# A change to a kernel

A Trainium2 kernel in Tile. Each change is traced through the code before it is run; then its result is given, and at the end why.

## The inputs

From the reference program:

~~~python
D_MODEL = 1024
BATCH = 1
SEQ = 512
DEPTH = 2
N_MIXERS = 2
N_CONV = (DEPTH + 1) // 2
N_ATTN = DEPTH // 2
CONV_WIDTH = 31
N_HEADS = 8
HEAD_DIM = D_MODEL // (2 * N_HEADS)
V_DIM = 2 * HEAD_DIM
Q_BLOCK = 128
NUM_BUCKETS = 32
MAX_EXACT = NUM_BUCKETS // 2
MAX_DISTANCE = 128
D_FF = int(math.ceil(8 * D_MODEL / 3 / 256) * 256)
PLE_DIM = 256
EPS = 1e-6
kernel_name = "hybrid_conformer_diffattn_trunk"
_drawn_inputs = setup_inputs
def setup_inputs(seed: int = 0) -> dict:
    key = jax.random.key(seed)
    ks = iter(jax.random.split(key, 64))
    f32 = jnp.float32
    def nrm(shape, scale):
        return jax.random.normal(next(ks), shape, f32) * scale
    def gain(shape):
        return 1.0 + nrm(shape, 0.05)
    D = D_MODEL
    return {
        "x": nrm((BATCH, SEQ, D), 1.0),
        "p": nrm((DEPTH, BATCH, SEQ, PLE_DIM), 1.0),
        "conv_norm_g": gain((N_CONV, D)),
        "conv_w_pw1": nrm((N_CONV, D, 2 * D), D ** -0.5),
        "conv_b_pw1": nrm((N_CONV, 2 * D), 0.02),
        "conv_dw_w": nrm((N_CONV, CONV_WIDTH, D), CONV_WIDTH ** -0.5),
        "conv_dw_b": nrm((N_CONV, D), 0.02),
        "conv_ln_g": gain((N_CONV, D)),
        "conv_ln_b": nrm((N_CONV, D), 0.02),
        "conv_w_pw2": nrm((N_CONV, D, D), D ** -0.5),
        "conv_b_pw2": nrm((N_CONV, D), 0.02),
        "attn_norm_g": gain((N_ATTN, D)),
        "attn_w_qkv": nrm((N_ATTN, D, 3 * D), D ** -0.5),
        "attn_q_norm_g": gain((N_ATTN, HEAD_DIM)),
        "attn_k_norm_g": gain((N_ATTN, HEAD_DIM)),
        "attn_lambda_q1": nrm((N_ATTN, HEAD_DIM), 0.1),
        "attn_lambda_k1": nrm((N_ATTN, HEAD_DIM), 0.1),
        "attn_lambda_q2": nrm((N_ATTN, HEAD_DIM), 0.1),
        "attn_lambda_k2": nrm((N_ATTN, HEAD_DIM), 0.1),
        "attn_sub_norm_g": gain((N_ATTN, V_DIM)),
        "attn_w_o": nrm((N_ATTN, D, D), D ** -0.5),
        "rel_bias": nrm((NUM_BUCKETS, N_HEADS), 0.5),
        "ffn_norm_g": gain((DEPTH, D)),
        "ffn_w_gate": nrm((DEPTH, D, D_FF), D ** -0.5),
        "ffn_w_up": nrm((DEPTH, D, D_FF), D ** -0.5),
        "ffn_w_down": nrm((DEPTH, D_FF, D), D_FF ** -0.5),
        "ple_norm_g": gain((DEPTH, D)),
        "ple_w_gate": nrm((DEPTH, D, D), D ** -0.5),
        "ple_w_proj": nrm((DEPTH, PLE_DIM, D), PLE_DIM ** -0.5),
    }
def setup_inputs(seed=0):
    import zlib
    import numpy as np
    out = dict(_drawn_inputs(seed))
    spreads = {}
    factors = {'conv_b_pw1': 3.077,
     'conv_ln_b': 3.371,
     'attn_q_norm_g': 3.123,
     'attn_k_norm_g': 3.233,
     'attn_lambda_k1': 2.939,
     'attn_lambda_k2': 4.573,
     'attn_sub_norm_g': 2.749,
     'ple_norm_g': 5.69}
    for name, (base, spread) in spreads.items():
        noise = np.random.default_rng([zlib.crc32(name.encode()), seed]).standard_normal(out[name].shape)
        drawn = base * np.exp(spread * noise) if base else spread * noise
        out[name] = __import__('jax').numpy.asarray(drawn.astype(out[name].dtype))
    for name, factor in factors.items():
        out[name] = (out[name] * factor).astype(out[name].dtype)
    return out
~~~

## The kernel

This version passes the check below.

~~~python
import math
from functools import partial
from contextlib import ExitStack, nullcontext
import numpy as np
import concourse.bass as bass
import concourse.tile as tile
from concourse import mybir
from concourse._compat import with_exitstack
from concourse.masks import make_identity
F32 = mybir.dt.float32
F32R = mybir.dt.float32r
AF = mybir.ActivationFunctionType
ALU = mybir.AluOpType
AX = mybir.AxisListType
PSUM = bass.MemoryType.PSUM
DRAM = bass.MemoryType.DRAM
P = 128
S = 512
D = 1024
NC = D // P
NH = 8
DH = 64
KW = 31
DFF = 2816
FC = DFF // P
PARTS = [(0, 8), (8, 8), (16, 6)]
EPS = 1e-6
LAMBDA_INIT = 0.8 - 0.6 * math.exp(-0.3 * 1)
NEG = -1.0e30
RW = 640
VEC = {}
_at = 0
for _n, _c in (
    ("conv_g", 8), ("b_pw1", 16), ("dw_b", 8), ("ln_g", 8), ("ln_b", 8), ("b_pw2", 8),
    ("attn_g", 8), ("ffn_g0", 8), ("ffn_g1", 8), ("ple_g0", 8), ("ple_g1", 8),
    ("sub_g", 1), ("q_g", 1), ("k_g", 1),
):
    VEC[_n] = (_at, _c)
    _at += _c
NV = _at
SHIFT = 1
WARM = 9
ALONE = (7,)
CUTS = 2
PE_TAPS = (0, 0, 0, 0, 0, 0, 0, 8)
POOL_TAPS = (10, 0, 11, 0, 11, 0, 0, 8)
PHASED = (1, 3, 5, 6)
NPH = 4
FG = P // NPH
LAGS = (KW + NPH - 2) // NPH + 1
LEAD = LAGS - 1
TAPS = []
for _c in range(NC):
    if _c in PHASED:
        TAPS += [(_c, g, m) for g in range(NPH) for m in (0, 4)] + [(_c, None, LAGS - 1)]
    else:
        TAPS += [(_c, j) for j in range(0, PE_TAPS[_c], 4)]
KDUP = "G"
HALVES = slice(0, DH), slice(DH, P)
LT = 2
LA = 3
SQ_ACT = True
PACK = True
E1 = True
GLO = 1
H2 = S // 2
LATE = {1: [(f"A{i}", 1, 2) for i in (0, 1, 2, 3)], 6: [(f"A{i}", 1, 2) for i in (4, 5, 6, 7)], 7: [(f"A{i}", 1, 2) for i in (8, 9, 10, 11)]}
WT = [("wth", 2, 2), ("wth", 2, 2), ("wtl", 2, 2), ("wtl", 2, 2)]
SPACE = (
    ({3: [("C0", 2, 4)] * 2, 4: [("C1", 2, 4)] * 2, 2: [("C2", 2, 4)] * 2, 5: WT, **LATE}, "C5", ("C3", "C3")),
    ({3: [("C0", 2, 4)] * 2, 4: [("C1", 2, 4)] * 2, 2: [(f"D{i}", 1, 2) for i in (0, 1, 4, 5)], 5: WT, **LATE}, "C5", ("C2", "C3")),
)
PLAIN = ((0, 0), (0, 1))
QKV = (("q", 0, (0, 0, 0, 0)), ("v", 0, (0, 1, 1, 0)), ("q", 1, (1, 1, 2, 2)), ("q", 2, (0, 1, 2, 0)), ("v", 1, (1, 2, 2, 2)), ("q", 3, (0, 2, 0, 1)))
@with_exitstack
def trunk(ctx, tc, xT, pT, wts, diag, dww, vec, rel, onehot, lamv, out):
    nc = tc.nc
    V, A, G, T = nc.vector, nc.scalar, nc.gpsimd, nc.tensor
    pool = ctx.enter_context(tc.tile_pool(name="sb", bufs=1))
    psum = ctx.enter_context(tc.tile_pool(name="ps", bufs=1, space=PSUM))
    dram = ctx.enter_context(tc.tile_pool(name="dr", bufs=1, space=DRAM))
    uid = [0]
    def sb(shape, tag, bufs, dt=F32):
        uid[0] += 1
        return pool.tile(shape, dt, tag=tag, name=f"{tag}_{uid[0]}", bufs=bufs)
    def ps(tag, bufs, shape=(P, S)):
        uid[0] += 1
        return psum.tile(list(shape), F32, tag=tag, name=f"{tag}_{uid[0]}", bufs=bufs)
    mm = lambda: ps("mm", 4)
    sc = lambda: ps("sc", 2)
    tp = lambda: ps("tp", 2)
    wk = lambda dt=F32, shape=(P, S): sb(list(shape), "wk", 4, dt)
    big = lambda dt=F32, shape=(P, S): sb(list(shape), "big", 5, dt)
    f = lambda ap: ap.bitcast(F32)
    vt = sb([P, 480], "vec", 1)[:, :NV]
    nc.scalar.dma_start(vt, vec)
    def col(name, i=0):
        a, _ = VEC[name]
        return vt[:, a + i : a + i + 1]
    ident = sb([P, P], "ident", 1)
    make_identity(nc, ident)
    ones_r = sb([P, P], "ones", 1, F32R)
    ones = f(ones_r)
    mhalf = sb([P, 2 * P], "mhalf", 1)[:, :8]
    V.memset(mhalf, -0.5)
    t = wk()[:, 0:P]
    V.memset(t, 1.0)
    V.tensor_copy(ones_r, t)
    t = tp()
    for k in range(WARM):
        T.matmul(t[:, 0:P], ident, ones, start=True, stop=True)
    wnext = [0]
    loaded = [None]
    def weight(n=1024, pieces=1, between=(), eng=V, after=None):
        i = wnext[0]
        wnext[0] += 1
        raw = sb([P, 1024], "wraw", 2)
        hi = sb([P, 1024], "whi", 4, F32R)
        lo = sb([P, 1024], "wlo", 4, F32R)
        for k in range(pieces):
            cut = slice(k * n // pieces, (k + 1) * n // pieces)
            loaded[0] = nc.sync.dma_start(raw[:, cut], wts[i, :, cut])
            if k < len(between):
                between[k]()
            A.copy(hi[:, cut], raw[:, cut])
            with tc.issue_after(after.ins) if after else nullcontext():
                eng.tensor_tensor(lo[:, cut], raw[:, cut], f(hi[:, cut]), ALU.subtract)
        return hi, lo
    def mm3(acc, a, b, first, last):
        (ah, al), (bh, bl) = a, b
        T.matmul(acc, al, bh, start=first, stop=False)
        T.matmul(acc, ah, bl, start=False, stop=False)
        return T.matmul(acc, ah, bh, start=False, stop=last)
    def wpart(w, k):
        return tuple(t[:, k * P : (k + 1) * P] for t in w)
    def both(t):
        return t[:, 0], t[:, 1]
    h = [sb([P, S], f"h{c}", 1) for c in range(NC)]
    def split_scaled(src, scale, hi, lo):
        A.activation(hi, src, AF.Copy, scale=scale)
        V.scalar_tensor_tensor(lo, src, scale, f(hi), ALU.mult, ALU.subtract)
    class Norm:
        def __init__(self, g, acc_engine=None):
            self.g, self.u, self.acc = g, [], sb([P, S], "acc", 1)
            self.eng = acc_engine or G
        def chunk(self, c):
            hi = sb([P, S], f"A{2 * c}", 1, F32R)
            lo = sb([P, S], f"A{2 * c + 1}", 1, F32R)
            split_scaled(h[c], col(self.g, c), hi, lo)
            self.u.append((hi, lo))
            if c == 0:
                A.activation(self.acc, h[c], AF.Square)
            else:
                sq = wk()
                self.square = A.activation(sq, h[c], AF.Square)
                self.last = self.eng.tensor_tensor(self.acc, self.acc, sq, ALU.add)
        def columns(self):
            t = tp()
            for b in range(4):
                T.matmul(t[:, b : b + 1], self.acc[:, b * P : (b + 1) * P], ones[:, 0:1], start=True, stop=True)
            return rsqrt_cols(t[:, 0:4], 4, 1.0 / D)
        def diagonal(self):
            self.dg = diagonal(self.columns())
        def rows(self):
            r = sb([P, S], "rb", 1)
            A.copy(r, spread(self.dg))
            return r
    last_v = [None]
    last_pow = [None]
    def rsqrt_cols(src, n, inv):
        v = sb([P, P // 2], "v8", 2)[:, :8]
        last_v[0] = V.tensor_scalar(v[:, :n], src, inv, EPS, ALU.mult, ALU.add)
        r = sb([P, P // 2], "r8", 2)[:, :8]
        last_pow[0] = G.tensor_tensor(r[:, :n], v[:, :n], mhalf[:, :n], ALU.pow)
        return r[:, :n]
    def diagonal(r):
        dg = wk()
        V.tensor_tensor(
            dg.rearrange("p (b t) -> p b t", b=4),
            ident.unsqueeze(1).to_broadcast([P, 4, P]),
            r.unsqueeze(2).to_broadcast([P, 4, P]),
            ALU.mult,
        )
        return dg
    def spread(dg):
        t = tp()
        T.matmul(t, ones, dg, start=True, stop=True)
        return t
    norm = Norm("conv_g")
    def load(c):
        return lambda: nc.sync.dma_start(h[c], xT[c])
    w0 = weight(pieces=2, between=(load(0),))
    norm.chunk(0)
    w1 = weight(pieces=2, between=(load(1), load(2)))
    pair_loads = [loaded[0]]
    pairs = [(w1, w0)]
    for c in range(3, NC):
        load(c)()
    dwt = sb([P, NC * KW], "C4", 2)
    nc.sync.dma_start(dwt, dww)
    for c in range(1, NC):
        norm.chunk(c)
    def pfeatures(layer, parts):
        for k, (hi, lo) in enumerate(parts):
            raw = sb([P, 1024], "wraw", 2)[:, :S]
            nc.sync.dma_start(raw, pT[layer, :, k * S : (k + 1) * S])
            A.copy(hi, raw)
            (G if layer == 0 else V).tensor_tensor(lo, raw, f(hi), ALU.subtract)
        return parts
    ph = pfeatures(0, [(sb([P, S], t, 2, F32R), sb([P, S], t, 2, F32R)) for t in ("wth", "wtl")])
    last_product = [None]
    def project(ph, m, w, o, step=lambda: None):
        acc = mm()
        for k in range(2):
            last_product[0] = mm3(acc, wpart(w, 2 * (m % 4) + k), ph[k], k == 0, k == 1)
            step()
        A.copy(o, acc)
        return o
    y = []
    PAD = KW - 1
    ups = {}
    accs = {}
    last_tap = [None]
    rb = None
    def half(w):
        acc = mm()
        for k in range(NC):
            mm3(acc, wpart(w, k), norm.u[k], k == 0, k == NC - 1)
        return acc
    def wt(c, j):
        return dwt[:, c * KW + j : c * KW + j + 1]
    def after_weights(c):
        return tc.issue_after(pair_loads[c].ins)
    def pe_taps(c):
        acc = accs[c] = sc() if c < NC - 2 else mm()
        if c in PHASED:
            return phased_taps(c, acc)
        for j in range(PE_TAPS[c]):
            if j % 4 == 0:
                n = min(4, PE_TAPS[c] - j)
                dg = sb([P, 4, P], f"D{2 + j // 4}", 1)
                with after_weights(c):
                    nc.sync.dma_start(dg[:, :n], diag[TAPS.index((c, j)), :, :n])
            last_tap[0] = T.matmul(
                acc, dg[:, j % 4], ups[c][:, j : j + S], start=(j == 0), stop=(j == PE_TAPS[c] - 1)
            )
    def phased_in(c, src):
        d = dram.tile([P, S], F32, tag=f"pi{c}", name=f"pi{c}")
        nc.sync.dma_start(d, src)
        xs = ups[c] = sb([P, NPH, LEAD + P], "C1", 2)
        G.memset(xs[:, :, :LEAD], 0.0)
        for i in range(NPH):
            nc.sync.dma_start(
                xs[i * FG : (i + 1) * FG, :, LEAD:],
                bass.AP(d.tensor, d.offset + i * P, [[S, FG], [FG * S, NPH], [1, P]]),
            )
    def phased_mats(c):
        i = TAPS.index((c, 0, 0))
        mats, k = [], 0
        for g in range(NPH):
            if g < 2:
                two = []
                for m in range(2):
                    two.append(sb([P, 4, P], f"D{(i + k) % 6}", 1))
                    nc.sync.dma_start(two[m], diag[i + 2 * g + m])
                    k += 1
            else:
                both_ = sb([P, 2, 4, P], "C5", 2)
                two = both_[:, 0], both_[:, 1]
                for m in range(2):
                    nc.sync.dma_start(two[m], diag[i + 2 * g + m])
            mats.append(two)
            if g == 0:
                last = sb([P, 4, P], f"D{(i + k) % 6}", 1)
                nc.sync.dma_start(last, diag[i + 2 * NPH])
                k += 1
        return mats, last
    def phased_taps(c, acc):
        with after_weights(c):
            mats, last = phased_mats(c)
        for g in range(NPH):
            for m in range(LAGS):
                w = last[:, g] if m == LAGS - 1 else mats[g][m // 4][:, m % 4]
                last_tap[0] = T.matmul(
                    acc[:, g * P : (g + 1) * P], w, ups[c][:, g, LEAD - m : LEAD - m + P],
                    start=(m == 0), stop=(m == LAGS - 1),
                )
    def phased_out(c):
        o = big()
        A.copy(o, accs[c])
        d = dram.tile([P, S], F32, tag=f"po{c}", name=f"po{c}")
        nc.scalar.dma_start(d, o)
        both_ = sb([P, 2, S], f"B{c}", 1)
        for g in range(NPH):
            nc.sync.dma_start(
                both_[g * FG : (g + 1) * FG, 1].rearrange("p (r n) -> p r n", r=NPH),
                bass.AP(d.tensor, d.offset + g * P, [[S, FG], [FG * S, NPH], [1, P]]),
            )
        tok = "p (n r) -> p n r"
        V.scalar_tensor_tensor(
            both_[:, 0].rearrange(tok, r=NPH), both_[:, 1].rearrange("p (r n) -> p n r", r=NPH), col("dw_b", c),
            shrow.rearrange(tok, r=NPH), ALU.add, ALU.add,
        )
        y.append(both_[:, 0])
    def other_taps(c):
        if c in PHASED:
            return phased_out(c)
        up, acc = ups[c], accs[c]
        tap = lambda j: up[:, j : j + S]
        a, b = PE_TAPS[c], PE_TAPS[c] + POOL_TAPS[c]
        pacc = wk()
        for j in range(a, b):
            if j == a:
                A.activation(pacc, tap(j), AF.Identity, scale=wt(c, j), bias=col("dw_b", c))
            else:
                pr = sb([P, S], f"C{2 + j % 2}", 2)
                A.activation(pr, tap(j), AF.Copy, scale=wt(c, j))
                G.tensor_tensor(pacc, pacc, pr, ALU.add)
        yc = sb([P, 2, S], f"B{c}", 1)
        if c == 0:
            sums["acc"] = yc[:, 1]
        yc = yc[:, 0]
        alone = c in ALONE
        sum_ = sc() if alone else acc
        if c == 0:
            V.tensor_scalar(sum_, tap(b), wt(c, b), None, ALU.mult)
        else:
            V.scalar_tensor_tensor(sum_, tap(b), wt(c, b), shrow, ALU.mult, ALU.add)
        for j in range(b + 1, KW):
            V.scalar_tensor_tensor(sum_, tap(j), wt(c, j), sum_, ALU.mult, ALU.add)
        V.tensor_tensor(yc, sum_, pacc, ALU.add)
        if alone:
            last_add[0] = V.tensor_tensor(yc, acc, yc, ALU.add)
        y.append(yc)
    shrow = sb([P, S], "shrow", 1)
    sums = {}
    macc = sb([P, S], "acc", 1)
    last_moment = [None]
    last_add = [None]
    def moments(c):
        if c == 0:
            t = tp()
            T.matmul(t, ones, y[0], start=True, stop=True)
            A.activation(shrow, t, AF.Copy, scale=-1.0 / P)
            V.scalar_tensor_tensor(y[0], t, -1.0 / P, y[0], ALU.mult, ALU.add)
            A.activation(sums["acc"], y[0], AF.Square)
            return
        sq = sums["sq"] = wk()
        A.activation(sq, y[c], AF.Square)
        if c == NC - 1:
            return
        eng = G if c < NC - 2 else V
        eng.tensor_tensor(sums["acc"], sums["acc"], sq, ALU.add)
        if c > 1:
            eng.tensor_tensor(macc, y[1] if c == 2 else macc, y[c], ALU.add)
    def add_moments(a, b, first, last):
        for k in range(8):
            src = (b if k < 4 else a)[:, k % 4 * P : (k % 4 + 1) * P]
            last_moment[0] = T.matmul(sums["cols"][:, k : k + 1], src, ones[:, 0:1], start=first and k == 0, stop=last and k == 7)
        T.matmul(sums["mean"], ones, a, start=first, stop=last)
    for c in range(NC):
        wa, wg = pairs[c]
        if c == 0:
            pg = half(wg)
            norm.diagonal()
            pa = half(wa)
            rb = norm.rows()
        if c + 1 < NC:
            pairs.append((weight(), weight())[::-1])
            pair_loads.append(loaded[0])
        if c > 0:
            pg = half(wg)
            if c - 1 not in PHASED:
                pe_taps(c - 1)
            pa = half(wa)
            if c - 1 in PHASED:
                pe_taps(c - 1)
        tg, ta = big(), big()
        V.tensor_tensor(tg, pg, rb, ALU.mult)
        gated = A.activation(tg, tg, AF.Sigmoid, bias=col("b_pw1", 8 + c))
        if c == NC - 1:
            with tc.issue_after(gated.ins):
                A.activation(sb([P, 8], "lam", 1), vt[:, :8], AF.Silu)
        V.tensor_tensor(ta, pa, rb, ALU.mult)
        if c in PHASED:
            up = big()
            phases, tok = "p (r n) -> p n r", "p (n r) -> p n r"
            V.scalar_tensor_tensor(
                up.rearrange(phases, r=NPH), ta.rearrange(tok, r=NPH), col("b_pw1", c),
                tg.rearrange(tok, r=NPH), ALU.add, ALU.mult,
            )
            phased_in(c, up)
        else:
            up = ups[c] = sb([P, S + PAD], "C0", 2)
            G.memset(up[:, :PAD], 0.0)
            V.scalar_tensor_tensor(up[:, PAD:], ta, col("b_pw1", c), tg, ALU.add, ALU.mult)
        if c > 0:
            other_taps(c - 1)
        if c == 1:
            moments(0)
        elif c > 3:
            moments(c - 3)
    pe_taps(NC - 1)
    other_taps(NC - 1)
    for c in range(NC - 3, NC):
        moments(c)
    pp = []
    def factor(after):
        m = len(pp)
        if m < 6:
            o = sb([P, S], f"D{m}", 1)
        elif m == 6:
            pw.append(sb([P, 2, S], "C4", 2))
            o = pw[2][:, 0]
        else:
            o = pw[2][:, 1]
        with tc.issue_after(after[0].ins):
            pp.append(project(ph, m, pw[m // 4], o))
    pw = [weight(), weight()]
    sums["mean"], sums["cols"] = tp(), tp()[:, 0:8]
    for _ in range(4):
        factor(last_tap)
    with tc.issue_after(last_product[0].ins):
        add_moments(y[NC - 1], sums["sq"], True, False)
        add_moments(macc, sums["acc"], False, True)
    for _ in range(2):
        factor(last_moment)
    vs = sb([P, P // 2], "v8", 2)[:, :8]
    V.tensor_scalar(vs, sums["cols"], 1.0 / D, None, ALU.mult)
    V.tensor_tensor(vs[:, 4:8], vs[:, 4:8], vs[:, 4:8], ALU.mult)
    V.tensor_tensor(vs[:, 0:4], vs[:, 0:4], vs[:, 4:8], ALU.subtract)
    r = rsqrt_cols(vs[:, 0:4], 4, 1.0)
    dg = wk()
    for b in range(4):
        A.activation(dg[:, b * P : (b + 1) * P], ident, AF.Copy, scale=r[:, b : b + 1])
    lrow = tp()
    with tc.issue_after(last_product[0].ins):
        last_product[0] = T.matmul(lrow, ones, dg, start=True, stop=True)
    for _ in range(2):
        factor(last_product)
    with tc.issue_after(last_pow[0].ins):
        drow = wk()
        A.mul(drow, sums["mean"], -1.0 / D)
        for c in range(NC):
            if c < 3:
                V.scalar_tensor_tensor(y[c], sums["mean"], -1.0 / D, y[c], ALU.mult, ALU.add)
            else:
                G.tensor_tensor(y[c], y[c], drow, ALU.add)
    z = []
    scaled = []
    with tc.manual_schedule(engines={V.engine, A.engine}):
        for c in range(NC + 2):
            if c < NC:
                scaled.append(V.tensor_tensor(y[c], y[c], lrow, ALU.mult))
                A.activation(y[c], y[c], AF.Silu, scale=col("ln_g", c), bias=col("ln_b", c))
                z.append((sb([P, S], f"A{2 * c}", 1, F32R), sb([P, S], f"A{2 * c + 1}", 1, F32R)))
                A.copy(z[c][0], y[c])
            if c >= 2:
                V.tensor_tensor(z[c - 2][1], y[c - 2], f(z[c - 2][0]), ALU.subtract)
    def linear(n_in, src, consume, group0=1, before=None, after=None, first=(None,) * 3):
        m = 0
        while m < NC:
            g = group0 if m == 0 else 1
            ws = [weight(n_in * P, after=first[i] if m == 0 else None) for i in range(g)]
            accs = [mm() for _ in range(g)]
            for k in range(n_in):
                if before:
                    before(k)
                for w_, a_ in zip(ws, accs):
                    mm3(a_, wpart(w_, k), src[k], k == 0, k == n_in - 1)
                    if after:
                        after()
            for i in range(g):
                consume(m + i, accs[i])
            m += g
    norm = Norm("ffn_g0")
    def add_conv(m, acc):
        V.scalar_tensor_tensor(h[m], acc, col("b_pw2", m), h[m], ALU.add, ALU.add)
        norm.chunk(m)
    linear(NC, z, add_conv, 3, first=(None, last_add[0], scaled[1]))
    def ffn(norm, after, space):
        homes, rtags, dtags = space
        rb = None
        def home(t, n, size):
            if size == 4:
                w = sb([P, 4, H2], t, n, F32R)
                return [w[:, 0:2], w[:, 2:4]]
            return [sb([P, 2, H2], t, n, F32R)]
        def combinations():
            us = []
            for c in range(NC):
                if c % 2 == 0:
                    us.append(sb([P, 2, S], f"B{4 + c // 2}", 1))
                V.scalar_tensor_tensor(us[c // 2][:, c % 2], h[c], col(norm.g, c), rb, ALU.mult, ALU.mult)
            part = lambda k, t: [us[2 * k + j][:, :, t * H2 : (t + 1) * H2] for j in range(2)]
            b11, b12, b21, b22 = part(0, 0), part(0, 1), part(1, 0), part(1, 1)
            made = {}
            for name, x, y, op in (
                (3, b22, b12, ALU.subtract), (4, b11, b21, ALU.subtract), (2, b11, None, None), (5, b22, None, None),
                (1, b11, b22, ALU.add), (6, b11, b12, ALU.add), (7, b21, b22, ALU.add),
            ):
                places = [home(*t) for t in homes[name]]
                his, los = places[: len(places) // 2], places[len(places) // 2 :]
                his, los = [t for p in his for t in p], [t for p in los for t in p]
                for j in range(2):
                    t = x[j]
                    if y:
                        t = wk(F32, (P, 2, H2))
                        G.tensor_tensor(t, x[j], y[j], op)
                    A.copy(his[j], t)
                    V.tensor_tensor(los[j], t, f(his[j]), ALU.subtract)
                made[name] = [(his[k // 2][:, k % 2], los[k // 2][:, k % 2]) for k in range(4)]
            return made
        turn = [0]
        def two_parts(raw):
            n = raw.shape[-1]
            hi = sb([P, 1024], "whi", 4, F32R)[:, :n]
            lo = sb([P, 1024], "wlo", 4, F32R)[:, :n]
            A.copy(hi, raw)
            V.tensor_tensor(lo, raw, f(hi), ALU.subtract)
            return [tuple(t[:, j : j + S] for t in (hi, lo)) for j in range(0, n, S)]
        def operands(i):
            turn[0] += 1
            r1 = sb([P, 1024], "wraw", 2)
            nc.sync.dma_start(r1, wts[i])
            r2 = sb([P, 1024], rtags, 2)
            nc.sync.dma_start(r2, wts[i + 2])
            nc.gpsimd.dma_start(r2[:, :S], wts[i + 2, :, S:], accum_op=ALU.add)
            d = sb([P, 1024], dtags[turn[0] % 2], 2)
            G.tensor_tensor(d[:, :S], r1[:, :S], r2[:, S:], ALU.subtract)
            G.tensor_tensor(d[:, S:], r1[:, :S], r1[:, S:], ALU.add)
            w = {}
            (w[3],) = two_parts(r1[:, :S])
            nc.gpsimd.dma_start(r1, wts[i + 2], accum_op=ALU.add)
            w[2], w[4] = two_parts(r2)
            w[1], w[5] = two_parts(d)
            w[6], w[7] = two_parts(r1)
            return w
        def swapped(t):
            return bass.AP(t.tensor, t.offset + H2, [list(t.ap[0]), [-H2, 2], [1, H2]])
        def halves(t):
            return t.rearrange("p (a s) -> p a s", a=2)
        def strassen(i, b):
            w = operands(i)
            def product(acc, name):
                for k in range(4):
                    mm3(acc, wpart(w[name], k), b[name][k], k == 0, k == 3)
            vp, qp, mp, xp = mm(), mm(), tp(), sc()
            product(vp[:, H2:], 3)
            product(vp[:, :H2], 4)
            o1, o2 = big(), wk()
            A.copy(o2, vp)
            product(qp[:, H2:], 2)
            product(qp[:, :H2], 5)
            V.tensor_tensor(halves(o2), swapped(qp), halves(o2), ALU.subtract)
            product(mp[:, :H2], 1)
            A.copy(o1[:, :H2], mp[:, :H2])
            A.mul(o1[:, H2:], mp[:, :H2], -1.0)
            V.tensor_tensor(o1, vp, o1, ALU.add)
            V.tensor_tensor(o1, o1, qp, ALU.subtract)
            product(xp[:, H2:], 6)
            product(xp[:, :H2], 7)
            V.tensor_tensor(o1, xp, o1, ALU.add)
            return o1, o2
        comb = None
        for at, (f0, n) in enumerate(PARTS):
            hid = []
            for pair in range(n // 2):
                hi, lo = (sb([P, 2, S], f"B{2 * pair + k}", 1, F32R) for k in range(2))
                for k in range(2):
                    hid.append((hi[:, k], lo[:, k]))
                if (at, pair) in PLAIN:
                    for i in range(2):
                        wg, wu = weight(), weight()
                        pg, pu = mm(), mm()
                        for k in range(NC):
                            mm3(pg, wpart(wg, k), norm.u[k], k == 0, k == NC - 1)
                        if rb is None:
                            norm.diagonal()
                        for k in range(NC):
                            mm3(pu, wpart(wu, k), norm.u[k], k == 0, k == NC - 1)
                        if rb is None:
                            rb = norm.rows()
                        tg, tu = big(), big()
                        V.tensor_tensor(tg, pg, rb, ALU.mult)
                        A.activation(tg, tg, AF.Silu)
                        V.tensor_tensor(tu, pu, rb, ALU.mult)
                        V.tensor_tensor(tu, tu, tg, ALU.mult)
                        A.copy(hi[:, i], tu)
                        V.tensor_tensor(lo[:, i], tu, f(hi[:, i]), ALU.subtract)
                    continue
                if comb is None:
                    comb = combinations()
                i = wnext[0]
                wnext[0] += 4
                gs = strassen(i, comb)
                for t in gs:
                    A.activation(t, t, AF.Silu)
                us = strassen(i + 1, comb)
                for o, (t, g) in enumerate(zip(us, gs)):
                    V.tensor_tensor(t, t, g, ALU.mult)
                    step = H2 - S if o else H2 + S
                    hs, ls = (bass.AP(x.tensor, x.offset + (S if o else 0), [list(x.ap[0]), [step, 2], [1, H2]]) for x in (hi, lo))
                    A.copy(hs, halves(t))
                    V.tensor_tensor(ls, halves(t), f(hs), ALU.subtract)
            def add(m, acc):
                V.tensor_tensor(h[m], acc, h[m], ALU.add)
                if at == len(PARTS) - 1:
                    after.chunk(m)
            linear(n, hid, add, 2)
    def ple(norm, pp, after, last_cuts=1):
        def sums(m, cuts=1):
            w = weight()
            for i in range(cuts):
                cut = slice(i * S // cuts, (i + 1) * S // cuts)
                acc = mm()[:, cut]
                for k in range(NC):
                    mm3(acc, wpart(w, k), tuple(t[:, cut] for t in norm.u[k]), k == 0, k == NC - 1)
                yield m, acc, cut
        def gate(m, acc, cut):
            t = big()[:, cut]
            V.tensor_tensor(t, acc, rb[:, cut], ALU.mult)
            A.activation(t, t, AF.Sigmoid)
            V.tensor_tensor(t, t, pp[m][:, cut], ALU.mult)
            V.tensor_tensor(h[m][:, cut], h[m][:, cut], t, ALU.add)
            after(m, cut)
        first = list(sums(0))
        norm.diagonal()
        second = list(sums(1))
        rb = norm.rows()
        for part in first + second:
            gate(*part)
        for m in range(2, NC):
            for part in sums(m, last_cuts if m == NC - 1 else 1):
                gate(*part)
    n2 = Norm("ple_g0")
    ffn(norm, n2, SPACE[0])
    norm = Norm("attn_g")
    ple(n2, pp, lambda m, cut: norm.chunk(m))
    rl = sb([33, NH], "big", 5)
    V.memset(rl, 1.0)
    oh = sb([33, RW], "C0", 2)
    with tc.issue_after(n2.square.ins):
        nc.scalar.dma_start(rl[0:32, :], rel)
        nc.scalar.dma_start(oh, onehot)
    brow = sb([NH, RW], "C1", 2)
    for k in range(2):
        t = tp()
        T.matmul(t[0:NH, 0 : RW // 2], rl, oh[:, k * (RW // 2) : (k + 1) * (RW // 2)], start=True, stop=True)
        V.tensor_copy(brow[:, k * (RW // 2) : (k + 1) * (RW // 2)], t[0:NH, 0 : RW // 2])
    scr = dram.tile([NH, RW], F32, tag="scr", name="scr")
    nc.scalar.dma_start(scr, brow)
    def bias(hd):
        b = sb([P, S], "bias", 2)
        nc.scalar.dma_start(b, bass.AP(scr.tensor, scr.offset + hd * RW, [[1, P], [1, S]]))
        return b
    lv = wk(F32, (P, 4, DH))
    nc.scalar.dma_start(lv, bass.AP(lamv.tensor, lamv.offset, [[0, P], [DH, 4], [1, DH]]))
    V.tensor_tensor(lv[:, 0:2], lv[:, 0:2], lv[:, 2:4], ALU.mult)
    lam = sb([P, 8], "lam", 1)
    V.tensor_reduce(out=lam[:, 0:2], in_=lv[:, 0:2], op=ALU.add, axis=AX.X)
    A.activation(lam[:, 0:2], lam[:, 0:2], AF.Exp)
    V.tensor_tensor(lam[:, 2:3], lam[:, 1:2], lam[:, 0:1], ALU.subtract)
    V.tensor_scalar(lam[:, 3:4], lam[:, 2:3], -LAMBDA_INIT, None, ALU.add)
    mlam = lam[:, 3:4]
    gains = lam[:, 4:6]
    V.tensor_scalar(gains[:, 0:1], col("q_g"), float(DH) ** -0.5, None, ALU.mult)
    V.tensor_scalar(gains[:, 1:2], col("sub_g"), 1.0 - LAMBDA_INIT, None, ALU.mult)
    u = norm.u
    rcol = [None]
    def slab(n=0):
        ws = [weight(eng=G if i < n else V) for i in range(4)]
        return [
            tuple(t[:, j * S : (j + 1) * S] for t in ws[k])
            for k in range(4)
            for j in range(2)
        ]
    def tokens(ws, tb, between=()):
        acc = mm()
        for k in range(NC):
            a = tuple(t[:, tb * P : (tb + 1) * P] for t in u[k])
            mm3(acc, a, ws[k], k == 0, k == NC - 1)
            if k < len(between) and between[k]:
                between[k]()
        if rcol[0] is None:
            r = sb([P, 4], "rcol", 1)
            V.tensor_copy(r, norm.columns())
            rcol[0] = r
        return acc, rcol[0][:, tb : tb + 1]
    val = {}
    def values(s, ws, tb, between):
        acc, r = tokens(ws, tb, between)
        vt_ = sb([P, 4, 2, P], f"B{4 * s + tb}", 1, F32R)
        a3 = acc.rearrange("p (h d) -> p h d", h=4)
        A.activation(vt_[:, :, 0, :], a3, AF.Copy, scale=r)
        V.scalar_tensor_tensor(vt_[:, :, 1, :], a3, r, f(vt_[:, :, 0, :]), ALU.mult, ALU.subtract)
        for i in range(4):
            val[4 * s + i, tb] = vt_[:, i].rearrange("p a d -> p (a d)")
    qk = {}
    def unit(pair, ws, tb, between):
        if tb == 0:
            qk[pair] = [sb([P, 2, S], f"C{i}", 2, F32R) for i in range(6)]
            for c in range(2):
                with tc.issue_after(n2.last.ins):
                    G.memset(f(qk[pair][4 + c][HALVES[1 - c]]), 0.0)
        acc, r = tokens(ws, tb, between)
        q = big()
        A.activation(q, acc, AF.Copy, scale=r)
        sq = wk()
        if SQ_ACT:
            A.activation(sq, acc, AF.Square, scale=r)
        else:
            G.tensor_tensor(sq, q, q, ALU.mult)
        ss = sb([P, P // 2], "v8", 2)[:, :8]
        V.tensor_reduce(out=ss, in_=sq.rearrange("p (g d) -> p g d", g=8), op=ALU.add, axis=AX.X)
        rs = rsqrt_cols(ss, 8, 1.0 / DH)
        q3 = q.rearrange("p (g d) -> p g d", g=8)
        G.tensor_tensor(q3, q3, rs.unsqueeze(2).to_broadcast([P, 8, DH]), ALU.mult)
        return pair, tb, q
    def unit_end(pair, tb, q):
        t = tp()
        for i in range(4):
            T.transpose(t[:, i * P : (i + 1) * P], q[:, i * P : (i + 1) * P], ident)
        t4 = t.rearrange("p (h c t) -> p h c t", h=2, c=2)
        cut = slice(tb * P, (tb + 1) * P)
        qs, ks, kl = qk[pair][0:2], qk[pair][2:4], qk[pair][4:6]
        qg, kg = gains[:, 0:1], col("k_g")
        for c in range(2):
            own, other = HALVES[c], HALVES[1 - c]
            A.activation(qs[c][own, :, cut], t4[own, :, 0], AF.Copy, scale=qg[own])
            A.activation(ks[c][own, :, cut], t4[own, :, 1], AF.Copy, scale=kg[own])
            if KDUP == "A":
                A.activation(ks[c][other, :, cut], t4[own, :, 1], AF.Copy, scale=kg[own])
            else:
                G.tensor_copy(ks[c][other, :, cut], f(ks[c][own, :, cut]))
        for c in range(2):
            own, other = HALVES[c], HALVES[1 - c]
            V.scalar_tensor_tensor(
                qs[c][other, :, cut], t4[own, :, 0], qg[own], f(qs[c][own, :, cut]), ALU.mult, ALU.subtract)
            V.scalar_tensor_tensor(
                kl[c][own, :, cut], t4[own, :, 1], kg[own], f(ks[c][own, :, cut]), ALU.mult, ALU.subtract)
    biases = {}
    stats = {}
    state = {}
    def stage_s(hd, qb):
        if qb == 0:
            biases[hd] = bias(hd)
        b = biases[hd]
        n = (qb + 1) * P
        brev = bass.AP(b.tensor, b.offset + (S - 1) - (S - n), [list(b.ap[0]), [-1, n]])
        qs, ks, kl = qk[hd // 2][0:2], qk[hd // 2][2:4], qk[hd // 2][4:6]
        i = hd % 2
        if qb == 0:
            stats[hd] = sb([P, 4, 6], "st", 2)
        es, st = [], stats[hd][:, qb]
        for c in range(2):
            cut = slice(qb * P, (qb + 1) * P)
            if not PACK or n > S // 2:
                acc = sc()
            elif c == 0:
                both = sc()
                acc = both[:, : S // 2]
            else:
                acc = both[:, S // 2 :]
            T.matmul(acc[:, :n], qs[c][:, i, cut], ks[c][:, i, 0:n], start=True, stop=False)
            T.matmul(acc[:, :n], qs[c][:, i, cut], kl[c][:, i, 0:n], start=False, stop=True)
            e = sb([P, S], ("acc", "rb")[qb % 2], 1) if c and E1 else big()
            V.tensor_tensor_reduce(
                out=e[:, :n], in0=acc[:, :n], in1=brev, scale=-1.0, scalar=3.0e38,
                op0=ALU.add, op1=ALU.min, accum_out=st[:, c : c + 1],
            )
            A.activation(e[:, :n], e[:, :n], AF.Exp, scale=-1.0, bias=st[:, c : c + 1], accum_out=st[:, 2 + c : 3 + c])
            es.append(e)
        V.reciprocal(st[:, 4:5], st[:, 3:4])
        V.scalar_tensor_tensor(st[:, 5:6], st[:, 4:5], mlam, st[:, 2:3], ALU.mult, ALU.mult)
        V.scalar_tensor_tensor(es[0][:, :n], es[1][:, :n], st[:, 5:6], es[0][:, :n], ALU.mult, ALU.add)
        state[hd, qb] = es[0]
    def stage_t(hd, qb):
        w_ = state[hd, qb]
        n = (qb + 1) * P
        t = tp()
        for k in range(qb + 1):
            T.transpose(t[:, k * P : (k + 1) * P], w_[:, k * P : (k + 1) * P], ident)
        hi, lo = sb([P, S], "wth", 2, F32R), sb([P, S], "wtl", 2, F32R)
        A.copy(hi[:, :n], t[:, :n])
        V.tensor_tensor(lo[:, :n], t[:, :n], f(hi[:, :n]), ALU.subtract)
        state[hd, qb] = hi, lo
    oacc = {}
    osb = {}
    def stage_a(hd, qb):
        if qb % 2 == 0:
            oacc[hd, qb // 2] = mm()
        o = oacc[hd, qb // 2][:, (qb % 2) * 2 * P : (qb % 2 + 1) * 2 * P]
        hi, lo = state[hd, qb]
        for k in range(qb + 1):
            cut = slice(k * P, (k + 1) * P)
            T.matmul(o, hi[:, cut], val[hd, k], start=(k == 0), stop=False)
            T.matmul(o[:, 0:P], lo[:, cut], val[hd, k][:, 0:P], start=False, stop=(k == qb))
        if qb % 2 == 1:
            if qb == 1:
                osb[hd] = sb([P, S], f"D{hd % 6}", 1)
            half = osb[hd][:, (qb // 2) * 2 * P : (qb // 2 + 1) * 2 * P].rearrange("p (a d) -> p a d", a=2)
            t4 = oacc[hd, qb // 2].rearrange("p (a c d) -> p a c d", a=2, c=2)
            A.copy(half, t4[:, :, 1])
            V.tensor_tensor(half, t4[:, :, 0], half, ALU.add)
        if qb == 3:
            o_ = osb[hd]
            sq = wk()
            A.activation(sq, o_, AF.Square)
            ss = sb([P, P // 2], "v8", 2)[:, :8]
            V.tensor_reduce(out=ss[:, 0:4], in_=sq.rearrange("p (g d) -> p g d", g=4), op=ALU.add, axis=AX.X)
            r0 = sb([P, 4], "r0", 1)
            V.reciprocal(r0, stats[hd][:, :, 2])
            V.tensor_tensor(ss[:, 0:4], ss[:, 0:4], r0, ALU.mult)
            V.tensor_tensor(ss[:, 0:4], ss[:, 0:4], r0, ALU.mult)
            rs = rsqrt_cols(ss[:, 0:4], 4, 1.0 / P)
            V.tensor_tensor(rs, rs, r0, ALU.mult)
            o3 = o_.rearrange("p (g d) -> p g d", g=4)
            G.tensor_tensor(o3, o3, rs.unsqueeze(2).to_broadcast([P, 4, P]), ALU.mult)
    ot = {}
    def stage_o(hd):
        t = tp()
        for i in range(4):
            T.transpose(t[:, i * P : (i + 1) * P], osb[hd][:, i * P : (i + 1) * P], ident)
        hi = sb([P, S], f"A{2 * hd}", 1, F32R)
        lo = sb([P, S], f"A{2 * hd + 1}", 1, F32R)
        split_scaled(t, gains[:, 1:2], hi, lo)
        ot[hd] = (hi, lo)
    todo = [(hd, qb) for hd in range(NH) for qb in range(4)]
    stages = []
    for n in range(len(todo) + LA):
        for stage, at in ((stage_s, n), (stage_t, n - LT), (stage_a, n - LA)):
            if 0 <= at < len(todo):
                stages.append((n, partial(stage, *todo[at])))
    def take(n):
        got, stages[:n] = [s for _, s in stages[:n]], []
        return got
    waiting = None
    for what, at, pace in QKV:
        ws = slab(GLO if at > 0 else 0)
        for tb in range(4):
            between = take(3 * pace[tb])
            between += [None] * (6 - len(between))
            if waiting:
                between.append(partial(unit_end, *waiting))
                waiting = None
            if what == "v":
                values(at, ws, tb, between)
            else:
                waiting = unit(at, ws, tb, between)
    unit_end(*waiting)
    done = [0]
    def step():
        if stages:
            n, s = stages.pop(0)
            s()
        else:
            n = 99
        while done[0] < NH and (n - LA - 3) // 4 > done[0]:
            stage_o(done[0])
            done[0] += 1
    ph = pfeatures(1, [both(sb([P, 2, S], t, 2, F32R)) for t in ("C0", "C1")])
    pp = []
    for m in range(NC):
        if m % 4 == 0:
            w = weight()
        step()
        if m < 2:
            o = sb([P, S], f"D{m + 2}", 1)
        elif m % 2 == 0:
            o2 = sb([P, 2, S], f"C{m // 2 + 1}", 2)
            o = o2[:, 0]
        else:
            o = o2[:, 1]
        pp.append(project(ph, m, w, o, step))
    def heads_until(k):
        while done[0] <= k:
            step()
    norm = Norm("ffn_g1")
    def add_attn(m, acc):
        V.tensor_tensor(h[m], acc, h[m], ALU.add)
        norm.chunk(m)
    linear(NC, ot, add_attn, 2, heads_until, step)
    n2 = Norm("ple_g1")
    ffn(norm, n2, SPACE[1])
    def store(m, cut):
        nc.sync.dma_start(out[m][:, cut], h[m][:, cut])
    ple(n2, pp, store, CUTS)
def _stationary(w):
    k, n = w.shape
    return w.reshape(k // P, P, n // P, P).transpose(2, 1, 0, 3).reshape(n // P, P, k)
def _moving(w):
    return w.reshape(4, 2, P, S).transpose(0, 2, 1, 3).reshape(4, P, 2 * S)
def _onehot():
    i = np.arange(RW)
    n = i - (P - 1)
    m = np.maximum(n, 1).astype(np.float32)
    large = 16 + (np.log(m / np.float32(16)) / np.float32(math.log(8)) * np.float32(16)).astype(np.int32)
    b = np.where(n < 16, np.maximum(n, 0), np.minimum(large, 31))
    oh = np.zeros((33, RW), np.float32)
    keep = n >= 0
    oh[b[keep], i[keep]] = 1.0
    oh[32, ~keep] = NEG
    return oh
def _layout(a):
    def pad(t):
        return np.concatenate([t, np.zeros(t.shape[:2] + (1024 - t.shape[2],), t.dtype)], 2) if t.shape[2] < 1024 else t
    tiles = []
    pw1 = _stationary(a["conv_w_pw1"][0])
    for c in range(NC):
        tiles += [pw1[8 + c], pw1[c]]
    def proj(i):
        t = _stationary(a["ple_w_proj"][i])
        return [t[4 * j : 4 * j + 4].transpose(1, 0, 2).reshape(P, 1024) for j in range(2)]
    def ffn(i):
        g, u = _stationary(a["ffn_w_gate"][i]), _stationary(a["ffn_w_up"][i])
        r = []
        for f0, n in PARTS:
            for c in range(f0, f0 + n):
                r += [g[c], u[c]]
            r += list(pad(_stationary(a["ffn_w_down"][i][f0 * P : (f0 + n) * P])))
        return r
    tiles += proj(0)
    tiles += list(_stationary(a["conv_w_pw2"][0]))
    tiles += ffn(0)
    tiles += list(_stationary(a["ple_w_gate"][0]))
    qkv = a["attn_w_qkv"][0]
    for what, at, _ in QKV:
        if what == "v":
            slab = qkv[:, 2 * D + at * S : 2 * D + (at + 1) * S]
        else:
            cols = []
            for hd in (2 * at, 2 * at + 1):
                cols += [qkv[:, hd * P : (hd + 1) * P], qkv[:, D + hd * P : D + (hd + 1) * P]]
            slab = np.concatenate(cols, 1)
        tiles += list(_moving(slab))
    tiles += proj(1)
    tiles += list(_stationary(a["attn_w_o"][0]))
    tiles += ffn(1)
    tiles += list(_stationary(a["ple_w_gate"][1]))
    dw = a["conv_dw_w"][0].reshape(KW, NC, P)
    diag = np.zeros((len(TAPS), P, 4, P), dw.dtype)
    f = np.arange(FG)
    for i, (c, *at) in enumerate(TAPS):
        if c not in PHASED:
            for k in range(min(4, PE_TAPS[c] - at[0])):
                diag[i, np.arange(P), k, np.arange(P)] = dw[at[0] + k, c]
            continue
        g0, m0 = at
        for k in range(4):
            g, m = (k, m0) if g0 is None else (g0, m0 + k)
            for a_ in range(NPH):
                for b_ in range(NPH):
                    lag = NPH * m + b_ - a_
                    if 0 <= lag < KW:
                        diag[i, a_ * FG + f, k, b_ * FG + f] = dw[KW - 1 - lag, c, g * FG + f]
    def chunks(v):
        return v.reshape(-1, P).T
    vecs = {
        "conv_g": a["conv_norm_g"][0], "b_pw1": a["conv_b_pw1"][0], "dw_b": a["conv_dw_b"][0],
        "ln_g": a["conv_ln_g"][0], "ln_b": a["conv_ln_b"][0], "b_pw2": a["conv_b_pw2"][0],
        "attn_g": a["attn_norm_g"][0], "ffn_g0": a["ffn_norm_g"][0], "ffn_g1": a["ffn_norm_g"][1],
        "ple_g0": a["ple_norm_g"][0], "ple_g1": a["ple_norm_g"][1], "sub_g": a["attn_sub_norm_g"][0],
        "q_g": np.tile(a["attn_q_norm_g"][0], 2), "k_g": np.tile(a["attn_k_norm_g"][0], 2),
    }
    cols = [chunks(vecs[n]) for n in VEC]
    return {
        "xT": a["x"][0].T.reshape(NC, P, S),
        "pT": a["p"][:, 0].transpose(0, 2, 1).reshape(2, 2, P, S).transpose(0, 2, 1, 3).reshape(2, P, 2 * S),
        "wts": np.stack(tiles),
        "diag": diag,
        "dww": dw.transpose(2, 1, 0).reshape(P, NC * KW),
        "vec": np.concatenate(cols, 1),
        "rel": a["rel_bias"],
        "onehot": _onehot(),
        "lamv": np.stack([a[f"attn_lambda_{n}"][0] for n in ("q1", "q2", "k1", "k2")]),
    }
def kernel(**inputs):
    import concourse.bacc as bacc
    from concourse.bass_utils import run_bass_kernel_spmd
    arrays = {k: np.ascontiguousarray(v) for k, v in _layout({k: np.asarray(v) for k, v in inputs.items()}).items()}
    nc = bacc.Bacc("TRN2", target_bir_lowering=False, num_devices=1, dynamic_dma_scratch_size=2048)
    ins = {
        k: nc.dram_tensor(f"in_{k}", v.shape, mybir.dt.from_np(v.dtype), kind="ExternalInput").ap()
        for k, v in arrays.items()
    }
    out = nc.dram_tensor("out_t", (NC, P, S), F32, kind="ExternalOutput").ap()
    with tile.TileContext(nc, schedule_with_timeline_sim=True) as tc:
        trunk(tc, *ins.values(), out)
    r = run_bass_kernel_spmd(nc, [{f"in_{k}": v for k, v in arrays.items()}], core_ids=[0])
    got = np.asarray(r.results[0]["out_t"])
    return np.ascontiguousarray(got.reshape(D, S).T)[None]
~~~

## The check

Each version is built for the chip and then run in the instruction-level simulator with its race detector on. The run must end, and the outputs must be finite and agree with the reference within bounds. A version can fail by a data race, a semaphore race, a deadlock, NaN or inf, wrong values, a read of memory that it has not written, or a refusal by the build. The simulator fills memory that was never written with NaN and refuses most reads of bytes that still belong to an earlier tile. Tile gives a tile its slot at its first write; tiles of one tag take their slots in the order in which the code first writes them, while other ready work may be reordered; a deadlock over slots is found when the kernel is built.

## Change 1, to the kernel above

~~~diff
--- before.py
+++ after.py
@@ -70,7 +70,7 @@
     ({3: [("C0", 2, 4)] * 2, 4: [("C1", 2, 4)] * 2, 2: [("C2", 2, 4)] * 2, 5: WT, **LATE}, "C5", ("C3", "C3")),
     ({3: [("C0", 2, 4)] * 2, 4: [("C1", 2, 4)] * 2, 2: [(f"D{i}", 1, 2) for i in (0, 1, 4, 5)], 5: WT, **LATE}, "C5", ("C2", "C3")),
 )
-PLAIN = ((0, 0), (0, 1))
+PLAIN = ((0, 0), (0, 1), (0, 2))
 QKV = (("q", 0, (0, 0, 0, 0)), ("v", 0, (0, 1, 1, 0)), ("q", 1, (1, 1, 2, 2)), ("q", 2, (0, 1, 2, 0)), ("v", 1, (1, 2, 2, 2)), ("q", 3, (0, 2, 0, 1)))
 @with_exitstack
 def trunk(ctx, tc, xT, pT, wts, diag, dww, vec, rel, onehot, lamv, out):
@@ -521,7 +521,7 @@
             return [tuple(t[:, j : j + S] for t in (hi, lo)) for j in range(0, n, S)]
         def operands(i):
             turn[0] += 1
-            r1 = sb([P, 1024], "wraw", 2)
+            r1 = sb([P, 1024], "C4" if turn[0] % 3 == 0 else "wraw", 2)
             nc.sync.dma_start(r1, wts[i])
             r2 = sb([P, 1024], rtags, 2)
             nc.sync.dma_start(r2, wts[i + 2])
~~~

### Trace

1. Hunks.
 - `PLAIN` gains `(0, 2)`: part 0, pair 2 of each `ffn` call takes the plain branch. Touched: tags `B4`/`B5` (bufs 1), `wraw`/`whi`/`lo` weights, `mm` banks, `big`, `norm.u` in `A0..A15`, and the place where `combinations()` is first called.
 - `operands`: every third `r1` takes tag `C4` (bufs 2, shape [P,1024]) instead of `wraw`.

2. Do the weight indices still match? Plain takes `wg, wu = weight(), weight()` twice, so four tiles in the order g, u, g, u. The Strassen branch took `i` with `wnext[0] += 4`, using i, i+2 for gate and i+1, i+3 for up. `_layout` appends `[g[c], u[c]]` per c. Both forms consume the same four tiles, so values agree.

3. Are the plain inputs alive at pair 2? `norm.u` lives in `A0..A15`. Those tags are next written by the `LATE` homes inside `combinations()`, which now runs later, at pair 3. `rb` was set in pair 0, so it exists. The inputs are sound.

4. C4 in layer 0. Size: `pw.append(sb([P, 2, S], "C4", 2))` is 4096 bytes and [P,1024] fp32 is 4096 bytes, so the slot does not grow. Holders: `dwt`, last read by `other_taps(7)`, and the `pw[2]` tile, holding `pp[6]` and `pp[7]` until `ple`. One slot is free. `turn` 3, 6, 9 take that slot one after another; each `r1` is finished after `two_parts(r1)`, whose readers need nothing later. No block comes from here.

5. C4 in layer 1. `qk[pair]` uses C4 for four pairs, all read by the end of `stage_s`. Then `sb([P, 2, S], f"C{m // 2 + 1}", 2)` with m=6 gives C4 for `pp[6]`, `pp[7]`. `SPACE[1]` names C0, C1, C2, C3, C5 and D tags, not C4. Again one slot rotates. The accumulating `nc.gpsimd.dma_start(r1, wts[i + 2], accum_op=ALU.add)` follows reads of `r1` under the same tile tracking, whatever the tag.

6. Now B tags. Part 0 has n=8, so pairs 0..3, with `f"B{2 * pair + k}"`:
 - pair 0: B0, B1
 - pair 1: B2, B3
 - pair 2: B4, B5
 - pair 3: B6, B7
 All have bufs 1. `combinations()` allocates `us` as `f"B{4 + c // 2}"`: B4, B5, B6, B7.

7. Before the change, at pair 2 the hi/lo tiles were only named. `comb = combinations()` wrote `us` into B4..B7 first, the seven combinations read them out into their homes, and `us` was released. Only then did `A.copy(hs, halves(t))` write hi in B4. Slots go by first write, so that order closed.

8. After the change, pair 2 runs plain: `A.copy(hi[:, i], tu)` and `V.tensor_tensor(lo[:, i], ...)` write B4 and B5 for i=0,1. These are `hid[4]` and `hid[5]`. Pair 3 then names B6/B7, finds `comb is None`, and calls `combinations()`. At c=0 it requests a B4 tile and its first write is `V.scalar_tensor_tensor(us[0][:, 0], h[0], ...)`. Is B4 free?

9. Readers of pair 2's hi: `linear(n, hid, add, 2)`, with `mm3(a_, wpart(w_, k), src[k], ...)` at k=4 and k=5, for every m from 0 to 7. The last reader is at m=7. Can that run before `combinations()`? Accumulation m=0 also needs k=6, 7, i.e. `hid[6]`, `hid[7]`, made by `strassen(i, comb)` at pair 3 from `comb`, made from `us`.

10. Could reordering help? `mm` has 4 slots; an accumulator frees only after `add` reads it, which needs k=7. So even with k=0..5 hoisted, at most four of the eight m can start, and m=7's read of B4 never issues. The cycle is: `us[0]` waits for B4's release, the release waits for the down projection, that waits for `hid[6]`, and that waits for `us[0]`. B5 gives the same cycle for `us[1]`. It holds on every schedule.

11. B6/B7 for `us[2]`, `us[3]` raise no such block, since pair 3's own tiles are first written after `us`.

12. Weighing: the C4 move looks sound, and the weight order holds. The slot cycle on B4 is certain in layer 0 and would recur in layer 1. No faulty data is reached first, since slot assignment happens while building. Forecast: the build should find a deadlock over tag B4.

Verdict before the run: it deadlocks (chance of passing: 3 in 100).

### Result

The version deadlocked.

~~~text
DeadlockException: Deadlock detected!
Tile C4_579_3188 (needed by I-3189, InstDMACopy from kernel.py::525) is waiting for a slot of tag 'C4' of pool 'sb' (bufs=2); all of that tag's slots are held by C4_271_1385, C4_526_2810.
Tile C5_544_2936 (needed by I-2937, InstDMACopy from kernel.py::527) is waiting for a slot of tag 'C5' of pool 'sb' (bufs=2); all of that tag's slots are held by C5_476_2426, C5_527_2812.
Tile B4_422_2218 (needed by I-2219, InstTensorScalarPtr from kernel.py::494) is waiting for a slot of tag 'B4' of pool 'sb' (bufs=1); all of that tag's slots are held by B4_398_2074.
Tile B5_423_2221 (needed by I-2222, InstTensorScalarPtr from kernel.py::494) is waiting for a slot of tag 'B5' of pool 'sb' (bufs=1); all of that tag's slots are held by B5_399_2075.
Tile whi_478_2432 (needed by I-2434, InstTensorCopy from kernel.py::519) is waiting for a slot of tag 'whi' of pool 'sb' (bufs=4); all of that tag's slots are held by whi_461_2308, whi_463_2313, whi_465_2317, whi_467_2321.
Tile wraw_495_2558 (needed by I-2561, InstDMACopy from kernel.py::122) is waiting for a slot of tag 'wraw' of pool 'sb' (bufs=2); all of that tag's slots are held by wraw_475_2424, wraw_492_2552.
If the tiles on a line above must be live at the same time, raise bufs= for their tag or give some of them another tag.
  line 988, in kernel: with tile.TileContext(nc, schedule_with_timeline_sim=True) as tc:
~~~

## Trying a fix

Steps 8 to 10 found this fault. B4_422 and B5_423 are the first two `us` tiles, kept out by pair 2's B4_398 and B5_399. The C4, C5, whi and wraw lines are later users stalled behind them. Those two `us` tiles need other slots.

~~~diff
--- before.py
+++ after.py
@@ -491,5 +491,5 @@
             for c in range(NC):
                 if c % 2 == 0:
-                    us.append(sb([P, 2, S], f"B{4 + c // 2}", 1))
+                    us.append(sb([P, 2, S], *(("C5", 2) if c < 4 else (f"B{4 + c // 2}", 1))))
                 V.scalar_tensor_tensor(us[c // 2][:, c % 2], h[c], col(norm.g, c), rb, ALU.mult, ALU.mult)
             part = lambda k, t: [us[2 * k + j][:, :, t * H2 : (t + 1) * H2] for j in range(2)]
~~~

`us[0]` and `us[1]` take the two C5 slots, already 4096 bytes each, so space does not grow. Earlier C5 tiles (`phased_mats`, `qk`) have finished in both layers. The first `r2` must now wait for the combinations, but these need no product of `operands`; their A homes wait only for pair 2's plain matmuls. B6 and B7 keep their order. The remaining risk is a stall that B4 hid, such as one on the rotating C4 slot, which looks unlikely. Chance of passing: 88 in 100.

The patched version passed the check.

The run confirms that moving `us[0]` and `us[1]` to `C5` cures the fault for the check, with no stall over the rotating `C4` slot; the patched version was not run on a chip. Both parts of the change stay. What is given up is overlap: the first `r2` load, in either layer, can no longer start before `us[0]` or `us[1]` is released. No run tested the `C4` line without the longer `PLAIN`.

## Why change 1 failed

The rule that decides the case comes from the check's text: Tile gives a slot at the first write, in code order within a tag. A single-slot tag therefore cannot hold a new tile whose contents are needed before the old tile's last reader can run.

In the passing kernel, `combinations()` ran at pair 2, before that pair's `hi` and `lo` were first written, so the same `us` tags were safe.

On a chip. The build stops while the instructions are being ordered, so no program exists and nothing reaches a chip.

The trace in hindsight. The forecast was right, by the real cause. Steps 8 to 10 decided it.

Step 3 is false in "Those tags are next written by the `LATE` homes": `LATE` names only `A0` to `A11`, and `A12` to `A15` are next written by `after.chunk`. Its conclusion stands.

Step 4's "`turn` 3, 6, 9" is an incomplete count: eight Strassen pairs give 16 turns per call, so 12 and 15 take `C4` too.

The patched version keeps the `C4` line and passes, which supports step 4's view that the line blocks nothing by itself. The recurrence in layer 1 was not shown by a run.

To carry over. When a change moves the first call of a helper later across loop trips, list the tags that the helper writes, and check whether tiles written meanwhile fill all the slots of such a tag and have readers that depend on the helper's own result. With a single slot, one such tile is enough.
